# A change to a kernel

A Trainium2 kernel in raw Bass. Each change is traced through the code before it is run; then its result is given, and at the end why.

## The inputs

From the reference program:

~~~python
D_MODEL = 1024
BATCH = 1
SEQ = 512
DEPTH = 1
DEC_BATCH = 8
DEC_SEQ = 16
PAST_LEN = 512
CHUNK = 64
N_MEM = 256
EPS = 1e-6
GDN_HEADS = 4
GDN_DK = 128
GDN_DV = 128
GDN_CONV = 4
GDN_QK = GDN_HEADS * GDN_DK
GDN_V = GDN_HEADS * GDN_DV
GDN_CONV_DIM = 2 * GDN_QK + GDN_V
SC_DIM = 256
SC_GROUPS = 4
SC_CONV = 3
SB_HEADS = 4
SB_DH = 64
SB_W = SB_HEADS * SB_DH
SB_BLOCK = 128
D_MIX = GDN_V + SC_DIM + SB_W
IN_SIZES = (GDN_QK, GDN_QK, GDN_V, GDN_V, GDN_HEADS, GDN_HEADS,
            SC_DIM, SC_DIM, SC_DIM, SB_W, SB_W, SB_W)
D_IN = 2 * GDN_QK + 2 * GDN_V + 2 * GDN_HEADS + 3 * SC_DIM + 3 * SB_W
MEM_HEADS = 4
MEM_DH = 128
MEM_W = MEM_HEADS * MEM_DH
D_FF = 2816
FFN_CONV = 3
kernel_name = "hybrid_streaming_encoder_step"
F32 = jnp.float32
~~~

The reference program's inputs, by name, type and shape:

~~~text
x_prompt: float32 [1, 512, 1024]
x_sample: float32 [8, 16, 1024]
mem_prompt: float32 [1, 256, 1024]
state_gdn: float32 [1, 8, 4, 128, 128]
cache_gdn_conv: float32 [1, 8, 3, 1536]
cache_sc_conv: float32 [1, 8, 2, 256]
cache_sb_k: float32 [1, 8, 512, 4, 64]
cache_sb_v: float32 [1, 8, 512, 4, 64]
cache_mem_k: float32 [1, 8, 256, 4, 128]
cache_mem_v: float32 [1, 8, 256, 4, 128]
cache_ffn_conv: float32 [1, 8, 2, 2816]
norm_mix_g: float32 [1, 1024]
w_in: float32 [1, 1024, 3592]
gdn_conv_w: float32 [1, 4, 1536]
gdn_A_log: float32 [1, 4]
gdn_dt_bias: float32 [1, 4]
gdn_norm_g: float32 [1, 128]
sc_conv_w: float32 [1, 3, 256]
sc_norm_g: float32 [1, 256]
sb_norm_g: float32 [1, 256]
w_mix_out: float32 [1, 1024, 1024]
norm_mem_g: float32 [1, 1024]
mem_in_norm_g: float32 [1, 1024]
w_mq: float32 [1, 1024, 512]
w_mk: float32 [1, 1024, 512]
w_mv: float32 [1, 1024, 512]
mq_norm_g: float32 [1, 128]
mk_norm_g: float32 [1, 128]
w_mo: float32 [1, 512, 1024]
norm_ffn_g: float32 [1, 1024]
w_gate: float32 [1, 1024, 2816]
w_up: float32 [1, 1024, 2816]
ffn_conv_w: float32 [1, 3, 2816]
w_down: float32 [1, 2816, 1024]
~~~

## The kernel

This version passes the check below. Parts that the changes do not touch are left out, as marked.

~~~python
import concourse.bass as bass
from concourse import mybir
from contextlib import ExitStack
F32 = mybir.dt.float32
F32R = mybir.dt.float32r
ALU = mybir.AluOpType
ACT = mybir.ActivationFunctionType
AX = mybir.AxisListType
P = 128
D_MODEL, SEQ, DEC_BATCH, DEC_SEQ, PAST_LEN = 1024, 512, 8, 16, 512
KD = D_MODEL // P
TOK = SEQ + DEC_BATCH * DEC_SEQ
PT = SEQ // P
NT = TOK // P
# ... lines 15 to 18 left out
SC_DIM, SB_W, SB_DH = 256, 256, 64
D_IN = 3592
D_FF = 2816
FT = D_FF // P
GAB = 2048
SCOL = GAB + 2 * HEADS
CKCOL = SCOL + 3 * SC_DIM + SB_W
# ... lines 26 to 28 left out
BLK = 2048
# ... lines 30 to 35 left out
R2 = R1 + 2 * KD * TOK * 4
R3 = R2 + 6 * BLK * 4
R5 = R3 + FT * TOK * 4
def hybrid_step(nc, A, O):
    ctx = ExitStack()
    with ctx:
# ... lines 42 to 56 left out
        mhi = at("mhi", [P, KD, N_MEM], R0, F32R)
        mlo = at("mlo", [P, KD, N_MEM], R0 + KD * N_MEM * 4, F32R)
# ... lines 59 to 62 left out
        hhi = at("hhi", [P, KD, TOK], R1, F32R)
        hlo = at("hlo", [P, KD, TOK], R1 + KD * TOK * 4, F32R)
# ... lines 65 to 80 left out
        mxhi = at("mxhi", [P, KD, TOK], R3 + 4 * TOK * 4, F32R)
        mxlo = at("mxlo", [P, KD, TOK], R1, F32R)
# ... lines 83 to 87 left out
        wraw = [at(f"wraw{n}", [P, BLK], R2 + BLK * 4 * n) for n in range(2)]
        whi = [at(f"whi{n}", [P, BLK], R2 + BLK * 4 * (2 + n), F32R) for n in range(2)]
        wlo = [at(f"wlo{n}", [P, BLK], R2 + BLK * 4 * (4 + n), F32R) for n in range(2)]
# ... lines 91 to 111 left out
        act = at("act", [P, FT, TOK], R3)
# ... lines 113 to 133 left out
        w8raw = keep("w8raw", [P, KD, 8])
        w8hi = keep("w8hi", [P, KD, 8], F32R)
        w8lo = keep("w8lo", [P, KD, 8], F32R)
# ... lines 137 to 157 left out
        cst = keep("cst", [P, 12, 27])
        scst = keep("scst", [P, 2, 18])
        qbl = at("qbl", [P, 2, DEC_BATCH, 32], R0 + 15456)
        fcw = at("fcw", [P, FT, 3], R5)
        cacheF = at("cacheF", [P, FT, 16], R5 + 288)
        fcst = at("fcst", [P, FT, 18], R5 + 1696)
        strow = at("strow", [27, GDN_DIM], R1 + 24576)
        scsrow = at("scsrow", [18, SC_DIM], R1 + 24576 + 6144)
        frow = at("frow", [16, D_FF], R5 + 3296)
        fsrow = at("fsrow", [18, D_FF], R5 + 3296)
        assert at_r5[0] <= 229344, at_r5[0]
        assert R5 + 3296 + D_FF * 4 <= R5 + 15360
        bank = [ctx.enter_context(nc.psum_tensor(f"bank{b}", [P, 512], F32)) for b in range(8)]
        bank_full = [sem(f"bank_full{b}") for b in range(8)]
        bank_free = [sem(f"bank_free{b}") for b in range(8)]
        w_loaded = [sem(f"w_loaded{n}") for n in range(2)]
        s = {n: sem(n) for n in (
            "eps_ready", "ident_ready", "consts", "small_loaded", "gmin_loaded", "gmix_loaded", *[f"x_loaded{n}" for n in range(XIN)], "rstd_ready", "xn_ready", "h_hi_ready",
            "w_hi_ready", "w_lo_ready", "w8_ready", "kstep", "conv_done", "sig_ready", "silu_done", "sq_ready", "rinv_ready",
            "l2_done", "gates", "gates_act", "rhs_ready", "dif_ready", "dt_ready", "dtu_ready", "small_exp",
            "lt_ready", "xt0_ready", "lm_ready", "kd_ready", "vc_loaded0", "vc_loaded1", "vc_loaded2", "vc_loaded3",
            *[f"kc_loaded{n}" for n in range(DEC_BATCH)], "A_ready", "q_blocks", "st_loaded", "vm_ready", "sqf_ready", "rf_ready", "y_ready",
            "yhi_ready", "ylo_ready", "xres_loaded", "gm_loaded", "f_loaded", "qsq_ready", "qr_ready", "qm_ready",
            "max_ready", "prob_ready", *[f"mc_loaded{n}" for n in range(DEC_BATCH)], "om_hi", "ffn_conv", "ffn_silu", "ahi_ready",
            "alo_ready", "out_sb", "out_mk", "out_mv", "out_rows", "out_frows", "out_pstate", "out_sstate",
            "out_y", "dve_chain", "act_chain", "pool_chain")}
        def flat(t):
            return t[:, :, :].rearrange("p a b -> p (a b)")
        def quad(b):
            return bank[b][:, :].rearrange("p (a b) -> p a b", a=4)
        def conv_s(t):
            return t[:, PAD + SEQ:PAD + SEQ + DEC_BATCH * (PAD + DEC_SEQ)].rearrange("p (b t) -> p b t", b=DEC_BATCH)
        def tri(i):
            return uptri if i < PT else up16
        def mixed(f):
            return qkvz[:, f, :] if f < 4 else yb[:, f - 4, :] if f < 6 else yc[:, f - 6, :]
        def dest1(n, mem, x):
            return mem[:, :, n * P:(n + 1) * P] if n < 2 else x[:, :, (n - 2) * P:(n - 1) * P]
        def at_banks(n):
            return 1 if SB_ITEMS[n][0] == "p" else 2
        turns = [0] * 8
        use = {}
        ring_at = [0, 0]
        ksteps = [0]
        ends = {}
        def filled(eng, key):
            b, n = use[key]
            eng.wait_ge(bank_full[b], n)
            return b
        def evacuated(eng, key):
            b, n = use[key]
            eng.wait_ge(bank_free[b], n)
        def passed(eng, key):
            kind, what = ends[key]
            if kind == "bank":
                filled(eng, what)
            else:
                eng.wait_ge(s["kstep"], what)
        blocks = []
        def cols(w, c0, n=256):
            blocks.append((w[:, c0:c0 + n].rearrange("(k p) c -> p k c", p=P), KD, n))
            return len(blocks) - 1
        def rows(w, k0, nk, c0):
            blocks.append((w[k0 * P:(k0 + nk) * P, c0:c0 + 512].rearrange("(k p) c -> p k c", p=P), nk, 512))
            return len(blocks) - 1
        B_MK = [rows(A["w_mk"], k, 4, 0) for k in (0, 4)]
        B_MV = [rows(A["w_mv"], k, 4, 0) for k in (0, 4)]
        B_CQ = cols(A["w_in"], SCOL + 3 * SC_DIM)
        B_CK = [rows(A["w_in"], k, 4, CKCOL) for k in (0, 4)]
        B_SB, B_SC, B_SX = [cols(A["w_in"], SCOL + SC_DIM * n) for n in range(3)]
        B_QKV = [cols(A["w_in"], 256 * n) for n in range(6)]
        B_Z = [cols(A["w_in"], 256 * n) for n in (6, 7)]
        B_OUT = [[rows(A["w_mix_out"], k, 4, 512 * h) for k in (4, 0)] for h in range(2)]
        B_MQ = [cols(A["w_mq"], 256 * n) for n in range(2)]
        B_MO = [[rows(A["w_mo"], 0, 4, 512 * h)] for h in range(2)]
        B_GU = [(cols(A["w_gate"], 256 * n), cols(A["w_up"], 256 * n)) for n in range(FT // 2)]
        B_DN = [[rows(A["w_down"], k, min(4, FT - k), 512 * h) for k in range(0, FT, 4)] for h in range(2)]
        NB = len(blocks)
        def wv(t, i):
            _, nk, n = blocks[i]
            return t[i % 2][:, 0:nk * n].rearrange("p (k c) -> p k c", k=nk)
# ... lines 239 to 254 left out
        WOVEN = [(name, i, c) for name, i in [("sC", B_SC), ("sx", B_SX)] + [(("qkv", n), b) for n, b in enumerate(B_QKV)]
# ... lines 256 to 260 left out
        def _(pe):
            T = nc.tensor
            def take(key, long=False):
                if long:
                    b = RING + ring_at[1] % 2
                    ring_at[1] += 1
                else:
                    b = ring_at[0] % RING
                    ring_at[0] += 1
                turns[b] += 1
                use[key] = (b, turns[b])
                if turns[b] > 1:
                    pe.wait_ge(bank_free[b], turns[b] - 1)
                return b
            def done(ins, key):
                ins.then_inc(bank_full[use[key][0]], 1)
            def step(ins, key):
                ins.then_inc(s["kstep"], 1)
                ksteps[0] += 1
                ends[key] = ("k", ksteps[0])
            def across(name, i, hi, lo, cs=(0, 1)):
                pe.wait_ge(s["w_lo_ready"], i + 1)
                wh, wl = wv(whi, i), wv(wlo, i)
                for c in cs:
                    keys = [(name, c, h) for h in range(2)]
                    bs = [take(k) for k in keys]
                    for k in range(KD):
                        for w, parts in ((wh, (hi, lo)), (wl, (hi,))):
                            for h in range(2):
                                for a in parts:
                                    ins = T.matmul(bank[bs[h]][:, 0:HALF], w[:, k, c * P:(c + 1) * P],
                                                   a[:, k, h * HALF:(h + 1) * HALF],
                                                   start=(k == 0 and w is wh and a is hi),
                                                   stop=(k == KD - 1 and w is wl))
                                if k == KD - 1 and w is wl:
                                    done(ins, keys[h])
                ends[i] = ("bank", keys[1])
            def across_half(name, i, h):
                pe.wait_ge(s["w_lo_ready"], i + 1)
                wh, wl = wv(whi, i), wv(wlo, i)
                hs = slice(h * HALF, (h + 1) * HALF)
                for c in range(2):
                    b = take((name, c, h))
                    for k in range(KD):
                        cs = slice(c * P, (c + 1) * P)
                        o = bank[b][:, 0:HALF]
                        T.matmul(o, wh[:, k, cs], hhi[:, k, hs], start=(k == 0), stop=False)
                        T.matmul(o, wh[:, k, cs], hlo[:, k, hs], start=False, stop=False)
                        ins = T.matmul(o, wl[:, k, cs], hhi[:, k, hs], start=False, stop=(k == KD - 1))
                    done(ins, (name, c, h))
                if h == 1:
                    ends[i] = ("bank", (name, 1, 1))
            def down(name, half, blks, left, tiles, ready=None, behind=lambda i: None):
                keys = [(name, half, t) for t in range(tiles)]
                bs = [take(k) for k in keys]
                nk = sum(blocks[i][1] for i in blks)
                k = 0
                for i in blks:
                    pe.wait_ge(s["w_lo_ready"], i + 1)
                    wh, wl = wv(whi, i), wv(wlo, i)
                    for kk in range(blocks[i][1]):
                        if ready:
                            ready(half, k)
                        hi, lo = left(half, k)
                        for t in range(tiles):
                            o = bank[bs[t]][:, :]
                            T.matmul(o, hi[:, t * P:(t + 1) * P], wh[:, kk, :], start=(k == 0), stop=False)
                            T.matmul(o, hi[:, t * P:(t + 1) * P], wl[:, kk, :], start=False, stop=False)
                            ins = T.matmul(o, lo[:, t * P:(t + 1) * P], wh[:, kk, :], start=False, stop=(k == nk - 1))
                            if k == nk - 1:
                                done(ins, keys[t])
                        if k < nk - 1:
                            step(ins, (name, half, k))
                        else:
                            ends[(name, half, k)] = ("bank", keys[-1])
                        k += 1
                    ends[i] = ends[(name, half, k - 1)]
                    behind(i)
            def rows_tile(name, half, blks, left, t):
                b = take((name, half, t))
                k, tt = 0, slice(t * P, (t + 1) * P)
                nk = sum(blocks[i][1] for i in blks)
                for i in blks:
                    if t == 0:
                        pe.wait_ge(s["w_lo_ready"], i + 1)
                    wh, wl = wv(whi, i), wv(wlo, i)
                    for kk in range(blocks[i][1]):
                        hi, lo = left(half, k)
                        T.matmul(bank[b][:, :], hi[:, tt], wh[:, kk, :], start=(k == 0), stop=False)
                        T.matmul(bank[b][:, :], hi[:, tt], wl[:, kk, :], start=False, stop=False)
                        ins = T.matmul(bank[b][:, :], lo[:, tt], wh[:, kk, :], start=False, stop=(k == nk - 1))
                        k += 1
                    if t == NT - 1 and k < nk:
                        step(ins, i)
                done(ins, (name, half, t))
                if t == NT - 1:
                    ends[blks[-1]] = ("bank", (name, half, t))
            def turn_rows(kind, n, src, ready):
                pe.wait_ge(s["xn_ready"], ready)
                for g in range(2):
                    b = take((kind, n, g))
                    for j in range(4):
                        ins = T.transpose(bank[b][:, j * P:(j + 1) * P], src[:, (4 * g + j) * P:(4 * g + j + 1) * P],
# ... lines 364 to 481 left out
            pe.wait_ge(s["w8_ready"], 2)
            for h in range(2):
                b = take(("gates", h))
                hs = slice(h * HALF, (h + 1) * HALF)
                for k in range(KD):
                    T.matmul(bank[b][0:8, 0:HALF], w8hi[:, k, :], hhi[:, k, hs], start=(k == 0), stop=False)
                    T.matmul(bank[b][0:8, 0:HALF], w8hi[:, k, :], hlo[:, k, hs], start=False, stop=False)
                    ins = T.matmul(bank[b][0:8, 0:HALF], w8lo[:, k, :], hhi[:, k, hs], start=False, stop=(k == KD - 1))
                done(ins, ("gates", h))
            down("ck", 0, B_CK, lambda h, k: (hhi[:, k, :], hlo[:, k, :]), NT)
# ... lines 492 to 497 left out
            across("sB", B_SB, hhi, hlo)
# ... lines 499 to 519 left out
            def squares(c):
                pe.wait_ge(s["sq_ready"], c + 1)
# ... lines 522 to 525 left out
            for j in range(4):
                across(("z", j // 2), B_Z[j // 2], hhi, hlo, (j % 2,))
# ... lines 528 to 535 left out
            pe.wait_ge(s["conv_done"], 14)
# ... lines 537 to 721 left out
            down("out", 0, B_OUT[0], left_y, NT, ready_y)
            for n in range(NT):
                rows_tile("out", 1, B_OUT[1], left_y, n)
# ... lines 725 to 826 left out
            for bt in range(DEC_BATCH):
# ... lines 828 to 839 left out
                for half in range(2):
                    b2 = take(("mo", half, n)) if kk == 0 else use[("mo", half, n)][0]
                    wh, wl = wv(whi, B_MO[half][0]), wv(wlo, B_MO[half][0])
# ... lines 843 to 855 left out
            for j in range(FT):
                ins = T.transpose(bank[b][:, 16 * j:16 * j + 16], frow[:, j * P:(j + 1) * P], ident[0:16, 0:16])
# ... lines 858 to 861 left out
            across_half(("gate", 0), B_GU[0][0], 0)
            turn_norm3(4)
            across_half(("up", 0), B_GU[0][1], 0)
# ... lines 865 to 867 left out
            across_half(("gate", 0), B_GU[0][0], 1)
            across_half(("up", 0), B_GU[0][1], 1)
            for j in range(1, FT // 2):
                across(("gate", j), B_GU[j][0], hhi, hlo)
                across(("up", j), B_GU[j][1], hhi, hlo)
            def ready_a(h, k):
                pe.wait_ge(s["alo_ready"], FT * h + k + 1)
            def left_a(h, k):
                n = (FT * h + k) % KD
                return hhi[:, n, :], hlo[:, n, :]
            down("dn", 0, B_DN[0], left_a, NT, ready_a)
            pe.wait_ge(s["ffn_conv"], FT)
            for g in range(6):
                b = take(("frow", g))
                for j in range(4 * g, min(FT, 4 * g + 4)):
                    ins = T.transpose(bank[b][0:18, (j % 4) * P:(j % 4 + 1) * P], fcst[:, j, :], ident[:, :])
                done(ins, ("frow", g))
            down("dn", 1, B_DN[1], left_a, NT, ready_a)
        @block.sync
        def _(sp):
            D = sp.dma_start
            def load_w(i):
                if i >= 2:
                    sp.wait_ge(s["w_lo_ready"], i - 1)
                D(wv(wraw, i), blocks[i][0]).then_inc(w_loaded[i % 2], 16)
            def load_rows(n):
                if n >= XIN:
                    sp.wait_ge(s["xn_ready"], n - XIN + 1)
                src = A["mem_prompt"][n * P:(n + 1) * P, :] if n < 2 else \
                    A["x_prompt"][(n - 2) * P:(n - 1) * P, :] if n < 2 + PT else A["x_sample"]
                D(xin[n % XIN][:, :], src).then_inc(s[f"x_loaded{n % XIN}"], 16)
            load_w(0)
            load_rows(0)
            D(gmin[:, :], A["mem_in_norm_g"].partition_broadcast(P)).then_inc(s["gmin_loaded"], 16)
            load_rows(1)
            load_rows(2)
            D(gmix[:, :], A["norm_mix_g"].partition_broadcast(P)).then_inc(s["gmix_loaded"], 16)
            load_w(1)
            load_rows(3)
            load_rows(4)
            load_w(2)
            for dst, src in small:
# ... lines 910 to 915 left out
            for i in range(3, B_OUT[0][0]):
                load_w(i)
                if i == B_CK[0]:
                    for t in range(2):
                        evacuated(sp, ("mk", 0, t))
                    D(O["p_mem_k"].rearrange("(t p) c -> p t c", p=P), mkout[:, :, :]).then_inc(s["out_mk"], 16)
                    for t in range(2):
                        evacuated(sp, ("mv", 0, t))
                    D(O["p_mem_v"].rearrange("(t p) c -> p t c", p=P), memv[:, :, :]).then_inc(s["out_mv"], 16)
                if i == B_QKV[1]:
                    for t in range(NT):
                        evacuated(sp, ("ck", 0, t))
                    for col, name in ((0, "sb_k"), (256, "sb_v")):
                        D(O["p_" + name].rearrange("(t p) c -> p t c", p=P), ckv[:, 0:PT, col:col + 256])\
                            .then_inc(s["out_sb"], 16)
                        D(O["s_" + name], ckv[:, PT, col:col + 256]).then_inc(s["out_sb"], 16)
            def load_k(bt):
                D(kraw[bt][:, :, :], A["cache_sb_k"][bt].rearrange("(j p) c -> p j c", p=P))\
                    .then_inc(s[f"kc_loaded{bt}"], 16)
            def load_v(bt):
                D(vraw[bt % 4][:, :, :], A["cache_sb_v"][bt].rearrange("(j p) c -> p j c", p=P))\
                    .then_inc(s[f"vc_loaded{bt % 4}"], 16)
            for bt in range(4):
                sp.wait_ge(s["w_lo_ready"], B_Z[bt // 2] + 1)
                load_k(bt)
            for c in range(2):
                for h in range(2):
                    filled(sp, (("z", 1), c, h))
            for bt in range(4, DEC_BATCH):
                load_k(bt)
            load_v(0)
            load_v(1)
            for g in range(4):
                evacuated(sp, ("strow", g))
            D(O["p_gdn_conv"], strow[0:3, :]).then_inc(s["out_rows"], 16)
            D(O["s_gdn_conv"], strow[3:27, :]).then_inc(s["out_rows"], 16)
            D(O["p_sc_conv"], scsrow[0:2, :]).then_inc(s["out_rows"], 16)
            D(O["s_sc_conv"], scsrow[2:18, :]).then_inc(s["out_rows"], 16)
            sp.wait_ge(s["out_rows"], 64)
            load_v(2)
            load_v(3)
            for n in range(2):
                filled(sp, ("kc", 2 * n + 1, 1))
                load_w(B_OUT[0][n])
            for x in (0, 1):
                passed(sp, ("av", N_P + x))
                for b2 in range(2):
                    load_v(4 + 2 * x + b2)
            evacuated(sp, ("dX", LEVELS - 1, PT - 1))
            evacuated(sp, ("dX", SAMPLE_LEVELS - 1, PT))
            for bt in range(DEC_BATCH):
                D(stS[:, bt, :, :], A["state_gdn"][bt].rearrange("h k v -> k h v")).then_inc(s["st_loaded"], 16)
            for i in B_OUT[1]:
                load_w(i)
            evacuated(sp, ("dS", PT - 1))
            D(O["p_gdn_state"].rearrange("h k v -> k h v"), stP[(PT - 1) % 2][:, :, :]).then_inc(s["out_pstate"], 16)
            for h in range(HEADS):
                for g in range(2):
                    evacuated(sp, ("dSs", h, g))
            for bt in range(DEC_BATCH):
                D(O["s_gdn_state"][bt].rearrange("h k v -> k h v"), stS[:, bt, :, :]).then_inc(s["out_sstate"], 16)
            sp.wait_ge(s["ylo_ready"], 8)
# ... lines 978 to 980 left out
            D(frow[0:16, :], A["cache_ffn_conv"].rearrange("b t c -> (b t) c")).then_inc(s["f_loaded"], 16)
# ... lines 982 to 984 left out
            for i in range(B_OUT[1][1] + 1, B_GU[0][0]):
# ... lines 986 to 989 left out
            filled(sp, (("mq", 1), 1, 1))
            for bt in range(DEC_BATCH):
                load_mem(bt, "cache_mem_k")
            for bt in range(DEC_BATCH):
                filled(sp, ("km", bt, 1))
                load_mem(bt, "cache_mem_v")
            for i in range(B_GU[0][0], B_DN[1][0] + 2):
                load_w(i)
            for g in range(6):
                evacuated(sp, ("frow", g))
            D(O["p_ffn_conv"], fsrow[0:2, :]).then_inc(s["out_frows"], 16)
            D(O["s_ffn_conv"], fsrow[2:18, :]).then_inc(s["out_frows"], 16)
            for i in range(B_DN[1][0] + 2, NB):
                load_w(i)
            for half in range(2):
                for t in range(NT):
                    evacuated(sp, ("dn", half, t))
# ... lines 1007 to 1009 left out
            for name, n in (("out_sb", 4), ("out_mk", 1), ("out_mv", 1), ("out_rows", 4), ("out_frows", 2),
                            ("out_pstate", 1), ("out_sstate", DEC_BATCH), ("out_y", 2 * NT)):
                sp.wait_ge(s[name], 16 * n)
        @block.gpsimd
        def _(pool):
# ... lines 1015 to 1025 left out
            def cut_lo(i):
                pool.wait_ge(s["w_hi_ready"], i + 1)
                G.tensor_tensor(wv(wlo, i), wv(wraw, i), wv(whi, i).bitcast(F32), ALU.subtract)\
                    .then_inc(s["w_lo_ready"], 1)
            for i in range(4):
                cut_lo(i)
            pool.wait_ge(s["w8_ready"], 1)
            G.tensor_tensor(w8lo[:, :, :], w8raw[:, :, :], w8hi[:, :, :].bitcast(F32), ALU.subtract)\
                .then_inc(s["w8_ready"], 1)
            cut_lo(4)
            cut_lo(5)
# ... lines 1037 to 1057 left out
            G.tensor_copy(lmask[:, 0, :], ident[:, :])
            for l in range(1, LEVELS):
                m = 1 << l
                v = lmask[:, l, :].rearrange("p (a b) -> p a b", b=m)
                u = uptri[:, :].rearrange("p (a b) -> p a b", b=m)
                ins = sel(out=v, in_=u, compare_op=ALU.is_ge, fill=0.0, base=0, pattern=[[-m, P // m], [0, m]],
                          channel_multiplier=1)
            link(ins)
            link(G.tensor_copy(up16[:, :], lmask[:, 4, :]))
            for l in range(LEVELS):
                up = lmask[:, l + 1, :] if l < LEVELS - 1 else uptri[:, :]
                link(G.tensor_tensor(lmask[:, l, :], up, lmask[:, l, :], ALU.subtract))
            link(G.tensor_tensor(newi[:, 0:P], same16[:, :], up16[:, :], ALU.subtract))
            for q in range(1, 8):
                link(G.tensor_tensor(newi[:, 0:16], newi[:, 0:16], newi[:, 16 * q:16 * q + 16], ALU.add))
# ... lines 1073 to 1080 stand in the diff
                    pool.wait_ge(s["lt_ready"], i - 1)
                G.tensor_tensor(scr[8 + i % 2][:, :, :], scr[4 + i % 2][:, :, :],
                                spread(tri(i)[:, :], 1, [P, HEADS, P]), ALU.mult).then_inc(s["dtu_ready"], 1)
            decays(0)
            for i in range(NT):
                if i + 1 < NT:
                    decays(i + 1)
                evacuated(pool, ("brow", i))
                link(G.tensor_tensor(XT[:, i, :, :], LT[:, i, :, :], spread(lmask[:, 0, :], 1, [P, HEADS, P]), ALU.mult))
                G.tensor_tensor(XT[:, i, :, :], spread(ident[:, :], 1, [P, HEADS, P]), XT[:, i, :, :], ALU.subtract)\
                    .then_inc(s["xt0_ready"], 1)
            for n, (l, i) in enumerate(LM_ORDER):
                if n >= 2:
                    filled(pool, ("Y",) + LM_ORDER[n - 2])
                G.tensor_tensor(scr[4 + n % 2][:, :, :], LT[:, i, :, :], spread(lmask[:, l, :], 1, [P, HEADS, P]),
                                ALU.mult).then_inc(s["lm_ready"], 1)
            for i in B_OUT[0]:
                cut_lo(i)
            evacuated(pool, ("vn", PT))
            for h in range(HEADS):
                if h >= 2:
                    filled(pool, ("dSs", h - 2, 1))
                G.tensor_tensor(vmask[h % 2][:, :, :], spread(scr[8 + PT % 2][:, h, :], 1, [P, DEC_BATCH, P]),
                                spread(own8[:, :], 2, [P, DEC_BATCH, P]), ALU.mult).then_inc(s["vm_ready"], 1)
            for n, f in enumerate(GN):
                if n == 0:
                    filled(pool, ("o", PT))
# ... lines 1108 to 1114 stand in the diff
            V = nc.scalar.activation
            e = act_e
            chain = [0]
            def link(ins):
                chain[0] += 1
                ins.then_inc(s["act_chain"], 1)
                e.wait_ge(s["act_chain"], chain[0])
            def cut_hi(i):
                e.wait_ge(w_loaded[i % 2], 16 * (i // 2 + 1))
                if i >= 2:
                    passed(e, i - 2)
                V(wv(whi, i), wv(wraw, i), ACT.Copy).then_inc(s["w_hi_ready"], 1)
            def rstd(col, n=1, width=D_MODEL):
                link(V(stat[:, 1, col:col + n], stat[:, 0, col:col + n], ACT.Ln, bias=epsc[:, :], scale=1.0 / width))
                V(stat[:, 2, col:col + n], stat[:, 1, col:col + n], ACT.Exp, scale=-0.5).then_inc(s["rstd_ready"], 1)
# ... lines 1130 to 1166 left out
            V(w8hi[:, :, :], w8raw[:, :, :], ACT.Copy).then_inc(s["w8_ready"], 1)
# ... lines 1168 to 1177 left out
            def gate(ct):
                e.wait_ge(s["conv_done"], ct + 3)
                V(cb[ct % 2][:, PAD:PAD + TOK], qkvz[:, ct, :], ACT.Sigmoid).then_inc(s["sig_ready"], 1)
# ... lines 1181 to 1192 left out
            def l2(c):
# ... lines 1194 to 1200 left out
                V(rA[c % 2][:, :], rA[c % 2][:, :], ACT.Exp, scale=-0.5).then_inc(s["rinv_ready"], 1)
# ... lines 1202 to 1237 left out
            cut_hi(B_CK[1])
            cut_hi(B_SB)
# ... lines 1240 to 1242 left out
            cut_hi(B_SC)
# ... lines 1244 to 1252 left out
            for n, (name, i, c) in enumerate(WOVEN):
# ... lines 1254 to 1260 left out
                elif name != "sx":
                    if ct < 2:
                        e.wait_ge(s["conv_done"], ct + 1)
                    else:
                        e.wait_ge(s["silu_done"], ct - 1)
# ... lines 1266 to 1268 left out
                if n == 9:
                    e.wait_ge(s["conv_done"], 2)
# ... lines 1271 to 1274 left out
            for j in range(4):
                if j == 0:
                    cut_hi(B_Z[1])
# ... lines 1278 to 1344 left out
            for l in range(1, LEVELS):
# ... lines 1346 to 1351 left out
                if l in (4, 5):
                    cut_hi(B_OUT[0][l - 4])
# ... lines 1354 to 1486 left out
            for j in range(FT // 2):
# ... lines 1488 to 1505 left out
            nxt = B_DN[0][0] + 2
            for n in range(2 * FT):
                half, k = divmod(n, FT)
                if n >= KD:
                    passed(e, ("dn",) + divmod(n - KD, FT))
                else:
                    filled(e, (("up", FT // 2 - 1), 1, 1))
                evacuated(e, (("up", k // 2), k % 2, 0))
                evacuated(e, (("up", k // 2), k % 2, 1))
                V(hhi[:, n % KD, :], act[:, k, :], ACT.Copy).then_inc(s["ahi_ready"], 1)
                if n % 4 == 3 and n >= KD and nxt < NB:
                    cut_hi(nxt)
                    nxt += 1
            while nxt < NB:
                cut_hi(nxt)
                nxt += 1
        @block.vector
        def _(dve):
            V = nc.vector
            chain = [0]
            def link(ins):
# ... lines 1527 to 1532 stand in the diff
                for g in range(2):
                    lo_part.count += 1
                    dve.wait_ge(s["h_hi_ready"], lo_part.count)
                    b, _ = use[(kind, n, g)]
                    V.tensor_tensor(lo[:, 4 * g:4 * g + 4], quad(b), hi[:, 4 * g:4 * g + 4].bitcast(F32), ALU.subtract)\
                        .then_inc(bank_free[b], 1)
            lo_part.count = 0
            def scaled1(n):
                dve.wait_ge(s["gmin_loaded" if n < 2 else "gmix_loaded"], 16)
                dve.wait_ge(s["rstd_ready"], n + 1 if n < 5 else n + 3)
                if n >= 2:
                    filled(dve, ("norm1", n - 2, 1))
                V.scalar_tensor_tensor(out=xn[n % 2][:, :], in0=xin[n % XIN][:, :], scalar=stat[:, 2, n:n + 1],
                                       in1=(gmin if n < 2 else gmix)[:, :], op0=ALU.mult, op1=ALU.mult)\
                    .then_inc(s["xn_ready"], 1)
# ... lines 1548 to 1560 left out
                b = filled(dve, ("mk", 0, t))
                for h in range(HEADS):
                    ins = V.scalar_tensor_tensor(out=mkout[:, t, h * P:(h + 1) * P], in0=bank[b][:, h * P:(h + 1) * P],
                                                 scalar=stat[:, 2, 17 + 4 * t + h:18 + 4 * t + h], in1=gmk[:, :],
                                                 op0=ALU.mult, op1=ALU.mult)
                ins.then_inc(bank_free[b], 1)
            lo1(3)
            scaled1(5)
            lo1(4)
            scaled1(6)
            lo1(5)
            lo1(6)
            b = filled(dve, ("cache", 0))
            V.tensor_copy(flat(cacheT), bank[b][:, 0:288])
            V.tensor_copy(flat(cacheS), bank[b][:, 288:320]).then_inc(bank_free[b], 1)
# ... lines 1576 to 1581 stand in the diff
                V.memset(t[:, 640:641], 1.0)
            for c in range(2):
                for h in range(2):
                    evacuated(dve, (("cq", 0), c, h))
            for h2 in range(2):
                r = slice(64 * h2, 64 * h2 + 64)
# ... lines 1588 to 1593 stand in the diff
                first = PAD + 1 - taps
                ts, os = conv_s(t), out[:, SEQ:TOK].rearrange("p (b t) -> p b t", b=DEC_BATCH)
                keep_n = taps - 1
                V.tensor_copy(state[:, 0:keep_n], t[:, PAD + SEQ - keep_n:PAD + SEQ])
                V.tensor_copy(state[:, keep_n:].rearrange("p (b t) -> p b t", b=DEC_BATCH),
                              ts[:, :, PAD + DEC_SEQ - keep_n:])
                for k in range(taps):
                    a, bb = t[:, first + k:first + k + SEQ], ts[:, :, first + k:first + k + DEC_SEQ]
                    if k == 0:
                        V.tensor_scalar(out[:, 0:SEQ], a, w[:, 0:1], None, ALU.mult)
                        ins = V.tensor_scalar(os, bb, w[:, 0:1], None, ALU.mult)
                    else:
                        V.scalar_tensor_tensor(out=out[:, 0:SEQ], in0=a, scalar=w[:, k:k + 1], in1=out[:, 0:SEQ],
                                               op0=ALU.mult, op1=ALU.add)
                        ins = V.scalar_tensor_tensor(out=os, in0=bb, scalar=w[:, k:k + 1], in1=os,
# ... lines 1609 to 1614 left out
            def gdn_conv(ct):
                t = cb[ct % 2]
                if ct >= 2:
                    dve.wait_ge(s["silu_done"], ct - 1)
# ... lines 1619 to 1621 left out
                conv(t, qkvz[:, ct, :], gcw[:, ct, :], 4, cst[:, ct, :], 3).then_inc(s["conv_done"], 1)
            def silu(ct):
                dve.wait_ge(s["sig_ready"], ct + 1)
                V.tensor_tensor(qkvz[:, ct, :], qkvz[:, ct, :], cb[ct % 2][:, PAD:PAD + TOK], ALU.mult)\
                    .then_inc(s["silu_done"], 1)
            def square(c):
                if c < 2:
                    passed(dve, ("av", N_P - 1))
                    dve.wait_ge(s["silu_done"], c + 1)
                if c >= 2:
                    filled(dve, ("l2", c - 2, 1))
                V.tensor_tensor(sqA[c % 2][:, :], qkvz[:, c, :], qkvz[:, c, :], ALU.mult).then_inc(s["sq_ready"], 1)
            def unit(c):
                dve.wait_ge(s["rinv_ready"], c + 1)
                V.scalar_tensor_tensor(out=qkvz[:, c, :], in0=qkvz[:, c, :], scalar=DK ** -0.5 if c < 4 else 1.0,
                                       in1=rA[c % 2][:, :], op0=ALU.mult, op1=ALU.mult).then_inc(s["l2_done"], 1)
            def short_conv(c):
# ... lines 1639 to 1655 left out
                V.tensor_tensor(yb[:, c, :], yb[:, c, :], scC[:, c, :], ALU.mult).then_inc(s["conv_done"], 1)
# ... lines 1657 to 1670 left out
            def strow_part():
                for g in range(3):
                    b = filled(dve, ("strow", g))
                    V.tensor_copy(strow[:, g * 512:(g + 1) * 512], bank[b][0:27, :]).then_inc(bank_free[b], 1)
                b = filled(dve, ("strow", 3))
                V.tensor_copy(scsrow[:, :], bank[b][0:18, 0:SC_DIM]).then_inc(bank_free[b], 1)
            def beta_decay():
                evacuated(dve, ("gates", 2))
                V.tensor_tensor(gtmp[:, 3], gba[:, :, 4:8], spread(dtb[:, :], 1, [P, NT, HEADS]), ALU.add)\
                    .then_inc(s["gates_act"], 1)
                dve.wait_ge(s["gates_act"], 2)
                link(V.tensor_scalar(gtmp[:, 0], gtmp[:, 0], 1.0, None, ALU.add))
                V.reciprocal(beta[:, :, :], gtmp[:, 0])
                link(V.tensor_scalar(gtmp[:, 2], gtmp[:, 3], 0.0, None, ALU.max))
                link(V.tensor_tensor(gtmp[:, 2], gtmp[:, 2], gtmp[:, 1], ALU.add))
# ... lines 1686 to 1700 stand in the diff
            for c in range(8):
                unit(c)
                if c + 2 < 8:
                    square(c + 2)
                if c == 1:
                    beta_decay()
                if c == 3:
                    strow_part()
            dve.wait_ge(s["l2_done"], 8)
            for t in att_m:
                ins = V.memset(t[:, 640:641], 1.0)
            link(ins)
            for n in range(N_P, NI):
                weights(n)
            passed(dve, ("av", NI - 1))
            def decay_part(i):
# ... lines 1717 to 1719 left out
                V.tensor_tensor(gcs[:, i, 2, :], gcs[:, i, 1, :], gcs[:, i, 0, :], ALU.subtract).then_inc(s["dif_ready"], 1)
# ... lines 1721 to 1723 left out
                for h in range(HEADS):
                    ins = V.tensor_scalar(scr[4 + i % 2][:, h, :], bank[b][:, h * P:(h + 1) * P], gcs[:, i, 0, h:h + 1], 0.0,
                                          ALU.subtract, ALU.min)
# ... lines 1727 to 1762 left out
            for l in range(1, LEVELS):
# ... lines 1764 to 1766 left out
                for i in TILES_AT[l]:
                    b = filled(dve, ("dX", l, i))
                    V.tensor_tensor(XT[:, i, :, :], XT[:, i, :, :], quad(b), ALU.subtract).then_inc(bank_free[b], 1)
# ... lines 1770 to 1821 left out
            def add_res(name, half, t):
                b = filled(dve, (name, half, t))
                c = slice(512 * half, 512 * half + 512)
                V.tensor_tensor(xres[:, t, c], xres[:, t, c], bank[b][:, :], ALU.add).then_inc(bank_free[b], 1)
# ... lines 1826 to 1836 left out
            for n in range(NT):
                add_res("out", 0, n)
            dve.wait_ge(s["gm_loaded"], 16)
            for n in range(NT):
                add_res("out", 1, n)
# ... lines 1842 to 1874 left out
            def om_part(i):
# ... lines 1876 to 1878 left out
                V.tensor_tensor(omlo[:, :, c], quad(b), omhi[:, :, c].bitcast(F32), ALU.subtract).then_inc(bank_free[b], 1)
# ... lines 1880 to 1902 left out
            def add_mem(n):
                add_res("mo", 0, n)
                add_res("mo", 1, n)
# ... lines 1906 to 1919 left out
            dve.wait_ge(s["f_loaded"], 64)
            b = filled(dve, ("cacheF", 0))
            V.tensor_copy(flat(cacheF), bank[b][:, 0:16 * FT]).then_inc(bank_free[b], 1)
            evacuated(dve, ("cacheF", 0))
            scaled_rows("norm3", 4, 12, gffn, xn3)
            for t in cb:
                ins = V.memset(t[:, 0:PAD], 0.0)
            link(ins)
            norm_lo("norm3", 3)
            norm_lo("norm3", 4)
            for j in range(FT // 2):
                for c in range(2):
                    ct = 2 * j + c
                    t = cb[ct % 2]
                    pads(t, cacheF[:, ct, :], 2)
# ... lines 1935 to 1940 stand in the diff
                    for h in range(2):
# ... lines 1942 to 1962 stand in the diff
        "cache_mem_k", "cache_mem_v", "cache_ffn_conv", "norm_mix_g", "w_in", "gdn_conv_w", "gdn_A_log", "gdn_dt_bias",
        "gdn_norm_g", "sc_conv_w", "sc_norm_g", "sb_norm_g", "w_mix_out", "norm_mem_g", "mem_in_norm_g", "w_mq", "w_mk",
        "w_mv", "mq_norm_g", "mk_norm_g", "w_mo", "norm_ffn_g", "w_gate", "w_up", "ffn_conv_w", "w_down"]
_SHAPES = {"x_prompt": (512, 1024), "x_sample": (128, 1024), "mem_prompt": (256, 1024), "state_gdn": (8, 4, 128, 128),
           "cache_gdn_conv": (8, 3, 1536), "cache_sc_conv": (8, 2, 256), "cache_sb_k": (8, 512, 256),
           "cache_sb_v": (8, 512, 256), "cache_mem_k": (8, 256, 512), "cache_mem_v": (8, 256, 512),
           "cache_ffn_conv": (8, 2, 2816)}
_OUTS = [("y_prompt", (512, 1024), (1, 512, 1024)), ("y_sample", (128, 1024), (8, 16, 1024)),
         ("p_gdn_state", (4, 128, 128), (1, 1, 4, 128, 128)), ("p_gdn_conv", (3, 1536), (1, 1, 3, 1536)),
         ("p_sc_conv", (2, 256), (1, 1, 2, 256)), ("p_sb_k", (512, 256), (1, 1, 512, 4, 64)),
         ("p_sb_v", (512, 256), (1, 1, 512, 4, 64)), ("p_mem_k", (256, 512), (1, 1, 256, 4, 128)),
         ("p_mem_v", (256, 512), (1, 1, 256, 4, 128)), ("p_ffn_conv", (2, 2816), (1, 1, 2, 2816)),
         ("s_gdn_state", (8, 4, 128, 128), (1, 8, 4, 128, 128)), ("s_gdn_conv", (24, 1536), (1, 8, 3, 1536)),
         ("s_sc_conv", (16, 256), (1, 8, 2, 256)), ("s_sb_k", (128, 256), (1, 8, 16, 4, 64)),
         ("s_sb_v", (128, 256), (1, 8, 16, 4, 64)), ("s_ffn_conv", (16, 2816), (1, 8, 2, 2816))]
def kernel(**inputs):
# ... lines 1979 to 1983 left out
    for name in _INS:
# ... lines 1985 to 1987 left out
        A[name] = nc.dram_tensor(f"in_{name}", a.shape, F32, kind="ExternalInput").ap()
# ... lines 1989 to 1993 left out
~~~

## The check

Each version is built for the chip and then run in the instruction-level simulator with its race detector on. The run must end, and the outputs must be finite and agree with the reference within bounds. A version can fail by a data race, a semaphore race, a deadlock, NaN or inf, wrong values, a read of memory that it has not written, or a refusal by the build. The simulator fills memory that was never written with NaN and refuses most reads of bytes that still belong to an earlier tile.

## Change 1, to the kernel above

~~~diff
--- before.py
+++ after.py
@@ -1073,8 +1073,6 @@
             link(G.tensor_copy(newm[0:64, 96:112], newi[0:64, 0:16]))
             link(G.tensor_copy(newm[64:P, 112:128], newi[64:P, 0:16]))
             G.tensor_scalar(newi[:, :], newm[:, :], -1.0, 1.0, ALU.mult, ALU.add).then_inc(s["consts"], 1)
-            for i in range(6, B_OUT[0][0]):
-                cut_lo(i)
             def decays(i):
                 pool.wait_ge(s["dt_ready"], i + 1)
                 if i >= 2:
@@ -1108,7 +1106,7 @@
                 pool.wait_ge(s["yhi_ready"], n + 1)
                 G.tensor_tensor(mxlo[:, f, :], mixed(f), mxhi[:, f, :].bitcast(F32), ALU.subtract)\
                     .then_inc(s["ylo_ready"], 1)
-            for i in range(B_OUT[0][1] + 1, NB):
+            for i in range(B_OUT[1][0], B_GU[0][0]):
                 cut_lo(i)
         @block.scalar
         def _(act_e):
@@ -1527,6 +1525,10 @@
                 chain[0] += 1
                 ins.then_inc(s["dve_chain"], 1)
                 dve.wait_ge(s["dve_chain"], chain[0])
+            def cut_lo(i):
+                dve.wait_ge(s["w_hi_ready"], i + 1)
+                V.tensor_tensor(wv(wlo, i), wv(wraw, i), wv(whi, i).bitcast(F32), ALU.subtract)\
+                    .then_inc(s["w_lo_ready"], 1)
             for t in cb:
                 V.memset(t[:, 0:PAD], 0.0)
             def lo_part(kind, n, hi, lo):
@@ -1576,6 +1578,7 @@
             for h in range(2):
                 b = filled(dve, ("gates", h))
                 V.tensor_copy(gT[:, h * HALF:(h + 1) * HALF], bank[b][0:8, 0:HALF]).then_inc(bank_free[b], 1)
+            cut_lo(B_CK[1])
             filled(dve, ("mv", 0, 1))
             link(V.memset(qbl[:, :, :, :], 0.0))
             for t in att_m:
@@ -1588,6 +1591,7 @@
                 ins = V.tensor_copy(qbl[r, :, :, 16 * h2:16 * h2 + 16],
                                     cq[r, :, SEQ:TOK].rearrange("p a (b t) -> p a b t", b=DEC_BATCH))
             ins.then_inc(s["q_blocks"], 1)
+            cut_lo(B_SB)
             b = filled(dve, ("gates", 2))
             V.tensor_copy(flat(gba), bank[b][:, 0:8 * NT]).then_inc(bank_free[b], 1)
             def conv(t, out, w, taps, state, npads):
@@ -1686,15 +1690,19 @@
                 V.scalar_tensor_tensor(out=gdec[:, :, :], in0=gtmp[:, 2], scalar=-1.0,
                                        in1=spread(nA[:, :], 1, [P, NT, HEADS]), op0=ALU.mult, op1=ALU.mult)\
                     .then_inc(s["gates"], 1)
+            cut_lo(B_SC)
             for n, (name, i, c) in enumerate(WOVEN):
                 ct = n - 4
                 if name == "sx":
                     short_conv(c)
                 elif ct >= 0:
                     gdn_conv(ct)
+                if c == 0:
+                    cut_lo(i + 1)
                 weights(n)
                 if ct >= 1:
                     silu(ct - 1)
+            cut_lo(B_Z[1])
             silu(11)
             square(0)
             square(1)
@@ -1935,6 +1943,7 @@
                     for h in range(2):
                         evacuated(dve, (("gate", j), c, h))
                     conv(t, act[:, ct, :], fcw[:, ct, :], 3, fcst[:, ct, :], 2).then_inc(s["ffn_conv"], 1)
+                cut_lo(28 + 2 * j)
                 for c in range(2):
                     ct = 2 * j + c
                     dve.wait_ge(s["ffn_silu"], ct + 1)
@@ -1942,21 +1951,27 @@
                         b = filled(dve, (("up", j), c, h))
                         hs = slice(h * HALF, (h + 1) * HALF)
                         V.tensor_tensor(act[:, ct, hs], act[:, ct, hs], bank[b][:, 0:HALF], ALU.mult).then_inc(bank_free[b], 1)
+                cut_lo(29 + 2 * j)
             def act_lo(n):
                 half, k = divmod(n, FT)
                 dve.wait_ge(s["ahi_ready"], n + 1)
                 V.tensor_tensor(hlo[:, n % KD, :], act[:, k, :], hhi[:, n % KD, :].bitcast(F32), ALU.subtract)\
                     .then_inc(s["alo_ready"], 1)
-            for n in range(FT + 4):
+            nxt = B_DN[0][0] + 2
+            for n in range(2 * FT):
+                if n == FT + 6:
+                    for t in range(NT):
+                        add_res("dn", 0, t)
+                    for g in range(6):
+                        b = filled(dve, ("frow", g))
+                        w = min(4, FT - 4 * g) * P
+                        V.tensor_copy(fsrow[:, 512 * g:512 * g + w], bank[b][0:18, 0:w]).then_inc(bank_free[b], 1)
                 act_lo(n)
-            for n in range(NT):
-                add_res("dn", 0, n)
-            for g in range(6):
-                b = filled(dve, ("frow", g))
-                w = min(4, FT - 4 * g) * P
-                V.tensor_copy(fsrow[:, 512 * g:512 * g + w], bank[b][0:18, 0:w]).then_inc(bank_free[b], 1)
-            for n in range(FT + 4, 2 * FT):
-                act_lo(n)
+                if n % 4 == 3 and n >= KD:
+                    cut_lo(nxt)
+                    nxt += 1
+            for i in range(nxt, NB):
+                cut_lo(i)
             for n in range(NT):
                 add_res("dn", 1, n)
 _INS = ["x_prompt", "x_sample", "mem_prompt", "state_gdn", "cache_gdn_conv", "cache_sc_conv", "cache_sb_k", "cache_sb_v",
~~~

### Trace

1. The hunks, in order.
 - Pool, 1073: removes the cuts for `range(6, B_OUT[0][0])` (`wlo`, `w_lo_ready`).
 - Pool, 1108: the last cut loop changes from `range(B_OUT[0][1] + 1, NB)` to `range(B_OUT[1][0], B_GU[0][0])`.
 - Vector, 1527: new `cut_lo(i)`, reading `wraw` and `whi`, writing `wlo`, incrementing `w_lo_ready`.
 - Vector, 1576 and 1588: `cut_lo(B_CK[1])`, `cut_lo(B_SB)`.
 - Vector, 1686: `cut_lo(B_SC)`, `cut_lo(i + 1)` inside WOVEN at `c == 0`, `cut_lo(B_Z[1])`.
 - Vector, 1935 and 1942: `cut_lo(28 + 2 * j)` and `cut_lo(29 + 2 * j)` in the FFN loop.
 - Vector, tail: `act_lo` merged into one loop with `add_res`, `fsrow` copies and cuts from `B_DN[0][0] + 2` up.

2. Block numbers from the order of the `cols` and `rows` calls: B_MK 0,1; B_MV 2,3; B_CQ 4; B_CK 5,6; B_SB 7; B_SC 8; B_SX 9; B_QKV 10 to 15; B_Z 16,17; B_OUT [[18,19],[20,21]]; B_MQ 22,23; B_MO 24,25. FT = 22, so B_GU has 11 pairs, (26,27) to (46,47). B_DN has six blocks per half, 48 to 53 and 54 to 59. NB = 60. The old Pool cuts were 0 to 5, 6 to 17, 18 and 19, 20 to 59, each once, which agrees with waits of the form `w_lo_ready >= i + 1`.

3. Operand legality. The new Vector cut reads `wraw` and the `F32` bitcast of `whi`, and writes `wlo`; all three are SBUF, all start at partition 0, fp32-sized. The Trainium skill's VectorE page warns about two SBUF inputs that start in different quadrants; both start at 0 here, so that closes.

4. Blocks 6 to 17. The Vector engine cuts 6, 7 and 8 by name. In WOVEN, pairs start with sC (8) and sx (9), then qkv 10 to 15, so `cut_lo(i + 1)` at c = 0 gives 9, 10, 11, ..., 16. A middle trip: qkv n=2 is i = 12 and cuts 13. The last, i = 15, cuts 16; then `cut_lo(B_Z[1])` cuts 17. None is missing or doubled. The exact `for c` clause of WOVEN is left out, but the comparison `c == 0` and `ct = n - 4` fit two entries per block.

5. Can the Pool's cut of 5 and the Vector cut of 6 increment out of order? The Pool's `cut_lo(5)` waits for `w_hi_ready >= 6`; the Vector `cut_lo(6)` waits for 7. `load_w(6)` waits `w_lo_ready >= 5`, which covers cut 4 only. `cut_hi(6)` waits for that load and `passed(e, 4)`, which covers block 4 only. The Vector cut also follows `filled(dve, ("gates", h))`, whose matmuls wait `w8_ready >= 2`; the Pool's second `w8_ready` increment stands before `cut_lo(4)`. None of these printed waits covers cut 5. The PE's `wait_ge(s["w_lo_ready"], 6)` for B_CK[0] could then be met by the wrong increment. Scalar lines 1202 to 1237 and PE lines 364 to 481, which might order the two, are left out. This stays a possible semaphore race, not a certain one.

6. The handover 17 to 18. The Pool's `cut_lo(18)` stands after its LM loop, which waits for `("Y",)` banks. The PE fills those after the z blocks, where it has waited `w_lo_ready >= 18`. Cut 17 has therefore incremented before cut 18. Closed by `across(("z", j // 2), ...)` and the `filled(pool, ("Y",) + ...)` wait.

7. The Pool's last loop: `range(B_OUT[1][0], B_GU[0][0])` is `range(20, 26)`, so 20, 21, 22, 23, 24, 25. Together with 0 to 19 the semaphore reaches 26.

8. The FFN loop: j = 0 cuts 28 and 29; j = 5 cuts 38 and 39; j = 10 cuts 48 and 49. The tail starts `nxt` at 50: n = 11 cuts 50, n = 15 cuts 51, and so on to n = 43, which cuts 58; `range(nxt, NB)` cuts 59. So 28 to 59 are covered once each. Who cuts 26 and 27? Pool stops at 25 and Vector begins at 28. No other hunk adds a cut. Left-out lines are unchanged, and the old counts already had exactly one increment per block, so no unseen line supplies a spare one without breaking the old correspondence.

9. Follow the gap. The PE reaches `across_half(("gate", 0), B_GU[0][0], 0)`, whose first line is `pe.wait_ge(s["w_lo_ready"], 27)`. The value is 26. The next possible increment is the Vector `cut_lo(28)` at j = 0. It stands after `evacuated(dve, (("gate", j), c, h))` for gate 0, banks that the PE fills only behind that wait. Independently, `cut_lo(28)` waits `w_hi_ready >= 29`; `cut_hi(28)` needs `load_w(28)`, and sync holds that load on `w_lo_ready >= 27`. The Pool has no work left. PE, Vector and Sync wait on each other with no increment able to arrive.

10. Does a later Vector cut escape program order? Vector is a strict FIFO queue in the Trainium skill's PSUM page, and `cut_lo(28)` is issued behind the blocked wait, so no.

11. The tail hunk. `add_res("dn", 0, t)` and the `fsrow` copies now run at n = 28 inside the loop, after 28 `act_lo` calls (0 to 27). The old code ran them after FT + 4 = 26 calls. `act_lo(26)` and `act_lo(27)` need `hhi` slots freed by `passed(e, ("dn", 0, 18))` and `("dn", 0, 19)`, steps of the first half that need nothing from `add_res`. At n = 27 `cut_lo(54)` needs whi slot 0 free of block 52, a half-0 block, so this placement alone adds no cycle. It is not reached in any case.

12. Weighing. Step 5 leaves a possible semaphore race early in the kernel, dependent on unseen ordering. Steps 7 to 9 give a certain stall on every schedule: `w_lo_ready` stops at 26 while gate 0 needs 27. The forecast is a hang at the first FFN gate block, with the semaphore race as the chief alternative.

Verdict before the run: it deadlocks (chance of passing: 2 in 100).

### Result

The version failed with a semaphore race.

~~~text
SemaphoreRace: DVE (I-9647) increments semaphore 132:w_lo_ready from 6 to 7 and is not ordered after SP (I-7511)'s wait for it >= 6, which can be met by Pool (I-7781) (incremented it to 6) and also by this update: on hardware the wait may pass after either.
~~~

## Trying a fix

Step 5 found this: Pool (I-7781) is `cut_lo(5)`, DVE (I-9647) is `cut_lo(B_CK[1])`, and the SP wait for 6 is in `load_w(7)`. The Vector cut needs a wait for cut 5. Steps 8 and 9 hold too: Pool must cut 26 and 27.

~~~diff
--- before.py
+++ after.py
@@ -1107,5 +1107,5 @@
                 G.tensor_tensor(mxlo[:, f, :], mixed(f), mxhi[:, f, :].bitcast(F32), ALU.subtract)\
                     .then_inc(s["ylo_ready"], 1)
-            for i in range(B_OUT[1][0], B_GU[0][0]):
+            for i in range(B_OUT[1][0], B_GU[1][0]):
                 cut_lo(i)
         @block.scalar
@@ -1527,4 +1527,5 @@
                 dve.wait_ge(s["dve_chain"], chain[0])
             def cut_lo(i):
+                dve.wait_ge(s["w_lo_ready"], i)
                 dve.wait_ge(s["w_hi_ready"], i + 1)
                 V.tensor_tensor(wv(wlo, i), wv(wraw, i), wv(whi, i).bitcast(F32), ALU.subtract)\
~~~

Each Vector cut now follows all lower counts, so 6 to 7 comes after the Pool's increment to 6, and 28 to 29 after the Pool's cut 27. The Pool's range becomes 20 to 27, so the total is 60. The new wait adds no cycle at block 6, as the Pool's cuts 4 and 5 need nothing later from Vector. The left-out places of `cut_hi` in WOVEN and the FFN loop remain the risk of a deadlock. Chance of passing: 77 in 100.

The patched version passed the check.

The pass fits both hunks: the wait closes the handover from block 5 to block 6, and the longer range supplies 26 and 27. No run tested either hunk alone, and the patched version was not run on a chip. The Vector cut of block 6 can no longer overlap the Pool's cut of block 5. For most later blocks the new wait repeats Vector's own program order. The forecast's doubt about `cut_hi` rested on left-out lines.

## Why change 1 failed

The deciding rule is settled for waits of this kind: an increment that a wait did not count must be ordered after that wait, or after the increments that the wait counted. Before the change, Pool alone made every increment of `w_lo_ready`, so its program order gave the second, and a count named a block.

A chip could be harmed too (not run); nothing shown says how often. If Vector finishes first, value 6 means that block 6, not 5, is cut. SP may then load block 7 over `wraw[1]` while Pool still reads it, and PE's wait for block 5 may pass on an unfinished `wlo[1]`.

The trace in hindsight. Step 5 found the shared counter but named only PE's wait; it quoted the `load_w` wait for block 6 and never took `load_w(7)`, whose wait is 6. It closed as "a possible semaphore race, not a certain one", and step 12 ranked it below the stall. The doubt rested on left-out lines and the ranking on a stall that comes on every schedule, whereas the check fails on missing order, wherever the run would end later. Blocks 6 and 7 come long before 26, and the printed waits already showed no order.

Step 6 holds, and the SP side, which it did not look at, agrees: SP waits for 18 before `load_k(2)`, hence before `load_w(18)`, which Pool's cut of block 18 needs. When `load_w(19)` waits for 18, SP has already seen that value.

Steps 7 to 9 hold by the printed code: blocks 26 and 27 had no cutter, a second fault that the failing run did not reach. The patched version gives both to Pool. Its pass fits that count, but no run showed the stall itself.

To carry over. When work counted by one semaphore is split between two engines, take each existing wait at the handover and ask whether the new engine's increment is ordered after it or after the old engine's last counted one. If it is ordered after neither, that outranks a later deadlock.
